# A change to a kernel

A Trainium2 kernel in raw Bass. Each change is traced through the code before it is run; then its result is given, and at the end why.

## The inputs

From the reference program:

~~~python
D_MODEL = 1024
BATCH = 1
SEQ = 1024
DEPTH = 1
DEC_BATCH = 8
DEC_SEQ = 4
PAST_LEN = 2048
PAGE_SIZE = 128
A_HEADS = 4
A_DK = 128
A_DV = 128
A_WIDTH = A_HEADS * A_DK
A_CHUNK = 64
ATT_GROUPS = ((128, 1), (512, 4), (2048, 16))
N_GROUPS = 3
G_HEADS = 4
HEAD_DIM = 128
ATT_WIDTH = N_GROUPS * G_HEADS * HEAD_DIM
ATT_BLOCK = 128
ROT_DIM = HEAD_DIM // 4
ROPE_THETA = 500000.0
SPLITS = (A_WIDTH, 2 * A_WIDTH, 3 * A_WIDTH, 4 * A_WIDTH,
          4 * A_WIDTH + ATT_WIDTH, 4 * A_WIDTH + 2 * ATT_WIDTH, 4 * A_WIDTH + 3 * ATT_WIDTH)
IN_COLS = 4 * A_WIDTH + 3 * ATT_WIDTH + 2 * D_MODEL
P_HEADS = 8
N_KEYS = 128
N_EXPERTS = N_KEYS * N_KEYS
P_QDIM = 256
P_HALF = P_QDIM // 2
P_TOPK = 16
P_BLOCK = 256
EPS = 1e-6
kernel_name = "hgrn2_dilated_window_peer_adaln_step"
_drawn_inputs = setup_inputs
def setup_inputs(seed: int = 0) -> dict:
    key = jax.random.key(seed)
    ks = iter(jax.random.split(key, 32))
    nrm = lambda shape, scale: jax.random.normal(next(ks), shape, jnp.float32) * scale
    gain = lambda shape: 1.0 + nrm(shape, 0.02)
    D = D_MODEL
    return {
        "x_prompt": nrm((BATCH, SEQ, D), 1.0),
        "x_sample": nrm((DEC_BATCH, DEC_SEQ, D), 1.0),
        "cache_kv_g1": nrm((DEPTH, DEC_BATCH, 2, G_HEADS, min(ATT_GROUPS[0][0], PAST_LEN), HEAD_DIM), 1.0),
        "cache_kv_g2": nrm((DEPTH, DEC_BATCH, 2, G_HEADS, min(ATT_GROUPS[1][0], PAST_LEN), HEAD_DIM), 1.0),
        "cache_kv_g3": nrm((DEPTH, DEC_BATCH, 2, G_HEADS, min(ATT_GROUPS[2][0], PAST_LEN), HEAD_DIM), 1.0),
        "state_hgrn": nrm((DEPTH, DEC_BATCH, A_HEADS, A_DK, A_DV), 1.0),
        "c_prompt": nrm((BATCH, D), 1.0),
        "c_sample": nrm((DEC_BATCH, D), 1.0),
        "w_ada": nrm((DEPTH, D, 6 * D), 0.5 * D ** -0.5),
        "b_ada": nrm((DEPTH, 6 * D), 0.02),
        "norm1_w": gain((DEPTH, D)),
        "norm2_w": gain((DEPTH, D)),
        "w_in": nrm((DEPTH, D, IN_COLS), D ** -0.5),
        "lb_logits": nrm((DEPTH + 1, A_WIDTH), 0.5),
        "hgrn_norm_w": gain((DEPTH, A_DV)),
        "q_norm_w": gain((DEPTH, HEAD_DIM)),
        "k_norm_w": gain((DEPTH, HEAD_DIM)),
        "w_branch_a": nrm((DEPTH, A_WIDTH, D), A_WIDTH ** -0.5),
        "w_branch_b": nrm((DEPTH, G_HEADS * HEAD_DIM, D), (G_HEADS * HEAD_DIM) ** -0.5),
        "w_out": nrm((DEPTH, D, D), D ** -0.5),
        "peer_wq": nrm((DEPTH, D, P_HEADS * P_QDIM), D ** -0.5),
        "peer_qn_w": gain((DEPTH, P_QDIM)),
        "peer_k1": nrm((DEPTH, P_HEADS, N_KEYS, P_HALF), P_HALF ** -0.5),
        "peer_k2": nrm((DEPTH, P_HEADS, N_KEYS, P_HALF), P_HALF ** -0.5),
        "peer_u": nrm((DEPTH, N_EXPERTS, D), D ** -0.5),
        "peer_v": nrm((DEPTH, N_EXPERTS, D), P_HEADS ** -0.5),
    }
def setup_inputs(seed=0):
    import zlib
    import numpy as np
    out = dict(_drawn_inputs(seed))
    spreads = {}
    factors = {'cache_kv_g1': 5.8,
     'cache_kv_g2': 5.959,
     'cache_kv_g3': 6.173,
     'norm1_w': 3.011,
     'norm2_w': 20.1,
     'hgrn_norm_w': 8.0,
     'q_norm_w': 8.0,
     'k_norm_w': 4.031,
     'peer_qn_w': 22.854}
    for name, (base, spread) in spreads.items():
        noise = np.random.default_rng([zlib.crc32(name.encode()), seed]).standard_normal(out[name].shape)
        drawn = base * np.exp(spread * noise) if base else spread * noise
        out[name] = __import__('jax').numpy.asarray(drawn.astype(out[name].dtype))
    for name, factor in factors.items():
        out[name] = (out[name] * factor).astype(out[name].dtype)
    return out
~~~

## The kernel

This version passes the check below. Parts that the changes do not touch are left out, as marked.

~~~python
import numpy as np
import concourse.bass as bass
from concourse import mybir
from contextlib import ExitStack
from dataclasses import dataclass
F32 = mybir.dt.float32
F32R = mybir.dt.float32r
U32 = mybir.dt.uint32
I32 = mybir.dt.int32
ALU = mybir.AluOpType
ACT = mybir.ActivationFunctionType
AX_X = mybir.AxisListType.X
P = 128
D = 1024
DC = D // P
SEQ = 1024
DEC_B, DEC_T, PAST = 8, 4, 2048
S_TOK = DEC_B * DEC_T
TOK = SEQ + S_TOK
# ... lines 20 to 28 left out
PH, TOPK, N_KEYS = 8, 16, 128
# ... lines 30 to 40 left out
class Span:
# ... lines 42 to 47 left out
    split: bool
    @property
    def tiles(self):
        out = [(k, P, self.first + k * P) for k in range(min(self.count, BLOCK) // P)]
        if self.samples:
            out.append((len(out), S_TOK, SEQ))
# ... lines 54 to 67 left out
def consts_phase(nc, sem, const):
    block_ready = sem("const_parts")
    with nc.Block() as block:
        @block.gpsimd
        def _(pool):
# ... lines 73 to 80 left out
            nc.gpsimd.iota(const["iota16"][:], pattern=[[1, TOPK]], base=0, channel_multiplier=0,
# ... lines 82 to 89 left out
class InWeights:
# ... lines 91 to 107 left out
        sp = self.nc.sync
# ... lines 109 to 111 left out
    def split(self, n, half):
# ... lines 113 to 116 left out
class Modulation:
# ... lines 118 to 143 left out
        sp = self.nc.sync
# ... lines 145 to 148 left out
        sp = self.nc.sync
# ... lines 150 to 152 left out
        sp = self.nc.sync
# ... lines 154 to 182 left out
    def sp(self, t):
        if t + 2 < MOD_BLOCKS:
            self.load(t + 2)
        if t + 1 < MOD_BLOCKS:
            self.load_bias(t + 1)
        if t - 2 >= MOD_FIRST:
            self.store(t - 2)
        if t == self.TURNS - 1:
            self.stored_until(MOD_BLOCKS)
    def pool(self, t):
        pass
# ... lines 194 to 198 left out
    def act(self, t):
        if t < MOD_BLOCKS:
            self.copy(t)
    def dve(self, t):
        if t - 1 >= MOD_FIRST and t - 1 < MOD_BLOCKS:
            self.rows(t - 1)
def opening_phase(nc, ph, span, const, x, modulation, in_weights, n_hi, n_lo, x_rows):
# ... lines 206 to 223 left out
    cols_done, gains_ready, moved, split = sem("gain_cols_done"), sem("gains_ready"), sem("n_moved"), sem("n_split")
# ... lines 225 to 253 left out
    def _(pool):
        in_weights.split(0, 0)
        in_weights.split(0, 1)
# ... lines 257 to 275 left out
    def _(pe):
# ... lines 277 to 281 left out
        def turn(n):
# ... lines 283 to 299 left out
        for n in range(N):
            turn(n)
# ... lines 302 to 357 left out
        sp, mod = self.nc.sync, self.mod
# ... lines 359 to 404 left out
def norm_phase(nc, ph, span, beside, const, gains, n_hi, n_lo, src_rows, held, keep_rows, peer_weights=None):
# ... lines 406 to 451 left out
    def _(act):
# ... lines 453 to 462 left out
        for n, w, at in tiles:
            if n + 1 < N:
                measure(n + 1)
            if not span.split:
# ... lines 467 to 470 left out
    def _(dve):
# ... lines 472 to 497 left out
        for n, w, at in tiles:
            if n + 1 < N:
                normalize(n + 1)
            if span.split:
# ... lines 502 to 540 left out
        self.nc, self.span, self.n_hi, self.n_lo, self.dram = nc, span, n_hi, n_lo, dram
# ... lines 542 to 550 left out
        self.before = len(column_blocks(BLOCK)) - self.BLOCKS
    def load(self, k, half):
        sp = self.nc.sync
# ... lines 554 to 556 left out
    def sp(self, t):
        sp = self.nc.sync
        if t in (1, 8):
            self.load(3, t // 8)
        u = t - 2
        if 0 <= u < self.UNITS:
            sp.wait_ge(self.staged, u + 1)
            row = T_GATE + u * P
            sp.dma_start(self.dram["h_t"][row:row + P, self.span.first:self.span.first + BLOCK], self.stage[:, u % 2, :]).then_inc(self.stored[u % 2], 16)
        if t == self.TURNS - 1:
            for s in range(2):
                sp.wait_ge(self.stored[s], 16 * (self.UNITS // 2))
# ... lines 569 to 593 left out
    def act(self, t):
        u = t - 1
        if 0 <= u < self.UNITS:
            act = self.nc.scalar
            act.wait_ge(self.unit_done, u + 1)
            at_least(act, self.stored[u % 2], 16 * (u // 2))
            act.copy(self.stage[:, u % 2, :], self.acc[:, u % 2, :]).then_inc(self.staged, 1)
def project_phase(nc, ph, span, beside, const, n_hi, n_lo, split_weights, ahead, x, consts, dram):
# ... lines 602 to 607 left out
    if span.split:
# ... lines 609 to 620 left out
    raw_in = split_weights.raw_in if span.split else [sem("in_w0_loaded"), sem("in_w1_loaded")]
# ... lines 622 to 629 left out
    W_SLOTS = GateBlocks.SLOTS if span.split else 2
    COST = 3.0 if span.split else 3.7
# ... lines 632 to 644 left out
    def _(sp):
        def load(n):
            if n >= (LOADED if span.split else len(blocks)):
                return
            if not span.split:
# ... lines 650 to 653 left out
        load(1 if span.split else 0)
        sp.dma_start(weights[:, 0, :], x["q_norm_w"].broadcast_to([P, DH])).then_inc(consts_in, 16)
        sp.dma_start(weights[:, 1, :], x["k_norm_w"].broadcast_to([P, DH])).then_inc(consts_in, 16)
        for n, w, at in tiles:
            for h in range(P // w):
                sp.dma_start(rot[h * w:(h + 1) * w, n].rearrange("p a b -> p (a b)"), consts["rot"][at:at + w, :]).then_inc(consts_in, 16)
        for n, (_, kind, to) in enumerate(blocks):
            load(n + (2 if span.split else 1))
            for u, s, r, (at, t0, k, cost) in numbered(n):
                sp.wait_ge(staged[s], r + 1)
                if kind == "T":
                    sp.dma_start(dram["h_t"][to + at * P:to + (at + 1) * P, span.first + t0:span.first + t0 + k],
                                 stage[:, s, 0:k]).then_inc(stored[s], 16)
                elif k == S_TOK:
                    for h in range(NH):
                        sp.dma_start(dram["qk" if kind == "QK" else "h_r"][t0:t0 + k, to + h * DH:to + (h + 1) * DH],
                                     stage[h * k:(h + 1) * k, s, 0:DH]).then_inc(stored[s], 16)
                else:
                    sp.dma_start(dram["qk" if kind == "QK" else "h_r"][t0:t0 + k, to:to + WB], stage[0:k, s, 0:WB]).then_inc(stored[s], 16)
                beside.sp(cost)
        if span.split:
            load(len(blocks) + 2)
            for half in range(2):
                sp.wait_ge(raw_in[half], 16 * LOADED)
        for s in range(SLOTS):
            sp.wait_ge(stored[s], stores_in(s, first[-1]))
    @block.gpsimd
    def _(pool):
        def split(n, half):
            if n >= SPLIT or not span.split:
                return
            at_least(pool, unit_done, first[n - W_SLOTS + 1] if n >= W_SLOTS else 0)
            split_weights.split(n, half)
        split(1, 0)
        split(1, 1)
        for n in range(len(blocks)):
            split(n + 2, 0)
            for j, (_, _, _, cost) in enumerate(units_of[n]):
                if j == len(units_of[n]) // 2:
                    split(n + 2, 1)
                beside.pool(cost)
    @block.scalar
    def _(act):
# ... lines 697 to 702 stand in the diff
                    for h in range(heads):
                        ins = nc.scalar.activation(square[:, h, :], acc[:, s, h * DH:(h + 1) * DH], ACT.Square,
                                                   accum_out=sums[:, s, h:h + 1])
                    order.link(ins)
                    nc.scalar.activation(roots[:, s, 0:heads], sums[:, s, 0:heads], ACT.Sqrt, bias=const["eps"][:],
                                         scale=1.0 / DH).then_inc(roots_done, 1)
                else:
# ... lines 710 to 716 stand in the diff
        link = order.link
        done = 0
# ... lines 719 to 724 stand in the diff
                    heads = 1 if k == S_TOK else NH
                    link(nc.vector.reciprocal(roots[:, s, 0:heads], roots[:, s, 0:heads]))
                    at_least(dve, stored[s], stores_in(s, r))
                    for h in range(heads):
                        cols = slice(h * DH, (h + 1) * DH)
                        ins = nc.vector.scalar_tensor_tensor(out=stage[:, s, cols], in0=acc[:, s, cols], scalar=roots[:, s, h:h + 1],
                                                             in1=weights[:, to // (G * WIDTH), :], op0=ALU.mult, op1=ALU.mult)
                    link(ins)
                    by_head = stage[:, s, 0:heads * DH].rearrange("p (h d) -> p h d", d=DH)
                    x1, x2 = by_head[:, :, 0:HALF_ROT], by_head[:, :, HALF_ROT:ROT]
                    cos = rot[:, tile, 0, :].unsqueeze(1).broadcast_to([P, heads, HALF_ROT])
                    sin = rot[:, tile, 1, :].unsqueeze(1).broadcast_to([P, heads, HALF_ROT])
                    nc.vector.tensor_tensor(turns[:, 0, 0:heads], x1, cos, ALU.mult)
                    nc.vector.tensor_tensor(turns[:, 1, 0:heads], x2, sin, ALU.mult)
                    nc.vector.tensor_tensor(turns[:, 2, 0:heads], x1, sin, ALU.mult)
# ... lines 740 to 746 stand in the diff
            b = n % W_SLOTS
            if span.split:
                pe.wait_ge(split_done, 2 * (n + 1))
            else:
                pe.wait_ge(raw_in[b], 16 * (n // 2 + 1))
            for u, s, r, (at, t0, k, cost) in numbered(n):
                at_least(pe, staged[s], r)
                for c in range(DC):
                    if sample_unit(kind, k):
                        for h in range(NH):
                            ins = nc.tensor.matmul(acc[h * k:(h + 1) * k, s, 0:DH], n_hi[:, c, at * P:at * P + k], w_all[:, b, c, h * DH:(h + 1) * DH],
                                                   start=(c == 0), stop=(c == DC - 1))
                        continue
                    for j, (w_part, n_part) in enumerate(terms):
                        start, stop = c == 0 and j == 0, c == DC - 1 and j == len(terms) - 1
                        if kind == "T":
                            ins = nc.tensor.matmul(acc[:, s, 0:k], w_part[b][:, c, at * P:(at + 1) * P],
                                                   n_part[:, c, t0:t0 + k], start=start, stop=stop)
                        else:
                            ins = nc.tensor.matmul(acc[0:k, s, 0:WB], n_part[:, c, at * P:at * P + k], w_part[b][:, c, :],
                                                   start=start, stop=stop)
                ins.then_inc(unit_done, 1)
                beside.pe(cost)
def hgrn_phase(nc, ph, span, beside, const, x, consts, dram, state, bounds, head_w, o_a, new_state_p, new_state_s):
    sb, psum, sem = ph.sb, ph.psum, ph.sem
    tiles = span.tiles
    N = len(tiles)
    N_P = len(span.full)
    f_raw, q_in, g_in = sb("f_raw", [P, 2, HEADS, P]), sb("q_in", [P, 2, HEADS, P]), sb("g_in", [P, 2, HEADS, P])
    v_in = sb("v_in", [P, 2, WIDTH])
    forget, key, logf = sb("forget", [P, HEADS, P]), sb("key", [P, HEADS, P]), sb("logf", [P, HEADS, P])
    both = lambda name: [sb(f"{name}{k}", [P, HEADS, P]) for k in range(2)]
    e_in, e_q, e_out, e_k = both("cum"), both("cum_mid"), both("cum_end"), both("e_k")
    decay = sb("decay", [P, 2, HEADS * DEC_B])
    k_rows = sb("k_rows", [P, HEADS, P])
    attn = sb("attn", [P, HEADS, P])
    nil = sb("nil", [CHUNK, BLOCK], mybir.dt.bfloat16)
    square, root, rstd = key, forget, forget
    normed = logf
    reset = sb("chunk_reset", [P, P])
    causal = sb("chunk_causal", [P, HEADS, P], I32)
    if span.samples:
        attn_s = sb("attn_s", [S_TOK, HEADS, S_TOK])
# ... lines 790 to 819 left out
    def cost(n):
        return 30.0 if n < N_P else 40.0
    @block.sync
    def _(sp):
# ... lines 824 to 857 left out
        for n, w, at in tiles:
            if n:
                load_rows(n + 1)
            beside.sp(cost(n) * (0.2 if w == S_TOK else 0.4))
            if w == S_TOK:
                for b in range(DEC_B):
                    sp.wait_ge(s_row, b + 1)
                    sp.dma_start(st_out[:, b * HEADS:(b + 1) * HEADS, :], state_out[:, b % 2]).then_inc(state_stored[b % 2], 16)
                    beside.sp(cost(n) * 0.075)
            else:
                for c in range(N_CH):
                    beside.sp(cost(n) * 0.1)
            load_raw(n + 2)
            beside.sp(cost(n) * 0.2)
# ... lines 872 to 879 left out
    def _(pool):
        beside.gap("pool", 4)
        beside.head("pool", 2)
        for n, w, at in tiles:
            beside.pool(cost(n) * (0.2 if w == S_TOK else 0.4))
            if w == S_TOK:
                for b in range(DEC_B):
                    beside.pool(cost(n) * 0.075)
            else:
                for c in range(N_CH):
                    beside.pool(cost(n) * 0.1)
            beside.pool(cost(n) * 0.2)
            beside.gap("pool", 1)
    @block.scalar
    def _(act):
# ... lines 895 to 931 left out
        for n, w, at in tiles:
            gates_in(n + 1)
            beside.act(cost(n) * (0.2 if w == S_TOK else 0.4))
            if w == S_TOK:
                silus(n)
                for b in range(DEC_B):
                    beside.act(cost(n) * 0.075)
            else:
                logs(n + 1)
                beside.act(cost(n) * 0.1)
                beside.act(cost(n) * 0.1)
                exps(n + 1)
                silus(n)
                for c in range(2, N_CH):
                    beside.act(cost(n) * 0.1)
# ... lines 947 to 952 left out
            beside.act(cost(n) * 0.2)
            beside.gap("act", 1)
    @block.vector
    def _(dve):
# ... lines 957 to 1027 left out
        for n, w, at in span.full:
# ... lines 1029 to 1033 left out
            beside.dve(cost(n) * 0.4)
            for c in range(N_CH):
# ... lines 1036 to 1048 left out
                beside.dve(cost(n) * 0.1)
            head_norm(n, s, P)
            beside.dve(cost(n) * 0.2)
        if span.samples:
# ... lines 1053 to 1057 left out
            beside.dve(cost(n) * 0.2)
# ... lines 1059 to 1061 left out
            for b in range(DEC_B):
# ... lines 1063 to 1071 left out
                beside.dve(cost(n) * 0.075)
            head_norm(n, s, S_TOK)
            beside.dve(cost(n) * 0.2)
    @block.tensor
    def _(pe):
# ... lines 1077 to 1100 left out
        for n, w, at in span.full:
# ... lines 1102 to 1107 left out
            beside.pe(cost(n) * 0.4)
# ... lines 1109 to 1112 left out
            for c in range(N_CH):
# ... lines 1114 to 1122 left out
                beside.pe(cost(n) * 0.1)
# ... lines 1124 to 1128 left out
            beside.pe(cost(n) * 0.2)
            beside.gap("pe", 1)
        if span.samples:
# ... lines 1132 to 1136 left out
            beside.pe(cost(n) * 0.2)
# ... lines 1138 to 1144 left out
            for b in range(DEC_B):
# ... lines 1146 to 1151 left out
                beside.pe(cost(n) * 0.075)
# ... lines 1153 to 1156 left out
            beside.pe(cost(n) * 0.2)
# ... lines 1158 to 1165 left out
def attention_tiles(span):
    def window(n):
        return lambda t: [(slice(0, P), t[n * P:(n + 1) * P, :])]
    def stream(r, n):
        return lambda t: [(slice(0, P), t[0:SEQ, :].rearrange("(i r) c -> r i c", r=GROUPS[1][1])[r][n * P:(n + 1) * P])]
    def four(m, n):
        return lambda t: [(slice(e * S_TOK, (e + 1) * S_TOK),
                           t[0:SEQ, :].rearrange("(i r) c -> r i c", r=GROUPS[2][1])[m * RES + e][n * S_TOK:(n + 1) * S_TOK])
# ... lines 1174 to 1184 left out
def attention_phase(nc, ph, span, beside, const, consts, dram, past_keys, q_s, s_rows):
# ... lines 1186 to 1222 left out
    def _(sp):
# ... lines 1224 to 1251 left out
        if pairs:
            sp.dma_start(q_rows[:], qk[SEQ:TOK, 0:NQ]).then_inc(q_rows_in, 16)
# ... lines 1254 to 1281 left out
    def _(pe):
        ident = const["ident"]
        turns = [0]
        def turn(srcs):
# ... lines 1286 to 1290 left out
        def score(j):
# ... lines 1292 to 1296 left out
            turn(lambda h: q_raw[:, s, h * DH:(h + 1) * DH])
            for e in range(k):
                turn(lambda h: k_raw[:, s, e, h * DH:(h + 1) * DH])
# ... lines 1300 to 1304 left out
        def sum_values(j):
# ... lines 1306 to 1308 left out
            for e in range(k):
                turn(lambda h: masked[:, s, h, e, :])
# ... lines 1311 to 1440 left out
def attention_constants():
# ... lines 1442 to 1451 left out
    pos = np.concatenate([np.arange(SEQ), np.tile(PAST + np.arange(DEC_T), DEC_B)]).astype(np.float32)
# ... lines 1453 to 1464 left out
def merge_phase(nc, ph, span, beside, const, past_values, consts, dram, q_s, s_rows, o_b, branch_weights):
# ... lines 1466 to 1507 left out
    def _(sp):
# ... lines 1509 to 1522 left out
        if span.samples:
            sp.dma_start(k_rows[:], dram["qk"][SEQ:TOK, NQ * DH:]).then_inc(rows_in, 16)
            sp.dma_start(mask[:].rearrange("p a b -> p (a b)"), consts["mask_sample"]).then_inc(consts_in, 16)
            sp.dma_start(v_new[:].rearrange("p a b -> p (a b)"), dram["h_r"][SEQ:TOK, R_V:R_V + G * WIDTH]).then_inc(consts_in, 16)
# ... lines 1527 to 1701 left out
def branch_phase(nc, ph, span, beside, const, x, dram, o_a, o_b, mix, new_kv_p, new_kv_s, weights, out_weights):
# ... lines 1703 to 1741 left out
    def _(act):
        n_kv = 0
        def store_kv(kg, kv):
            keep = min(GROUPS[kg][0], SEQ)
            table, at = (dram["qk"], (G + kg) * WIDTH) if kv == 0 else (dram["h_r"], R_V + kg * WIDTH)
            cols = table[:, at:at + WIDTH]
            act.dma_start(new_kv_p[kg][0, 0, kv].rearrange("h t d -> t h d"),
                          cols[SEQ - keep:SEQ].rearrange("t (h d) -> t h d", h=HEADS)).then_inc(kv_stored, 16)
            for h in range(HEADS):
                act.dma_start(new_kv_s[kg][0, :, kv, h],
                              cols[SEQ:TOK, h * DH:(h + 1) * DH].rearrange("(b t) d -> b t d", b=DEC_B)).then_inc(kv_stored, 16)
# ... lines 1753 to 1863 left out
def query_phase(nc, ph, span, beside, const, x, dram, n_hi, n_lo, next_gains, weights):
# ... lines 1865 to 1871 left out
    UNITS = 2 * PH
# ... lines 1873 to 1875 left out
    if span.split:
# ... lines 1877 to 1895 left out
    C_Q = (3 if span.split else 7.0) * DC * sum(max(0.11, k * 0.00046) for _, k in pieces)
# ... lines 1897 to 1899 left out
    def heads(query, norm, rest, after):
        query(0, 0)
        query(0, 1)
        for h in range(PH):
            if h + 1 < PH:
                query(h + 1, 0)
            norm(h)
            if h + 1 < PH:
# ... lines 1908 to 1911 left out
    def _(sp):
        def load_w(u):
            if 1 < u < UNITS:
                if span.split:
# ... lines 1916 to 1919 left out
        def load_keys(h):
            if h < PH:
                at_least(sp, key_turned, h - 1)
                weights.load_keys(h)
        def query(h, j):
            load_w(2 * h + j + (2 if span.split else 1))
# ... lines 1926 to 1928 left out
        def rest(h):
            for n, w, at in tiles:
                sp.wait_ge(score_copied, h * N + n + 1)
                if w == P:
                    for e in range(2):
                        row = ((at // 64 + e) * PH + h) * 64
                        sp.dma_start(dram["scores"][row:row + 64, :], stage[e * 64:(e + 1) * 64, n, :]).then_inc(stored[n], 16)
                else:
                    row = SEQ * PH + h * S_TOK
# ... lines 1938 to 1943 left out
        for n in range(N):
            sp.wait_ge(stored[n], 16 * stores[n] * PH)
    @block.gpsimd
    def _(pool):
        order = Order(pool, split_own)
        def split(u):
            if u >= UNITS or not span.split:
# ... lines 1951 to 1956 left out
        def query(h, j):
            split(2 * h + j + 1)
# ... lines 1959 to 1962 left out
        split(0)
        heads(query, lambda h: None, rest, lambda h: beside.after_head("pool", h))
    @block.tensor
    def _(pe):
        def query(h, j):
# ... lines 1968 to 1974 left out
            if span.split:
# ... lines 1976 to 2038 left out
    def _(act):
# ... lines 2040 to 2048 left out
        def norm(h):
# ... lines 2050 to 2056 left out
            if h + 1 < PH:
# ... lines 2058 to 2062 left out
class Alone:
    def pe(self, us):
        pass
    dve = act = pool = sp = pe
    def pace(self, much):
        pass
    def scores_stored(self, wait):
        pass
    def after_head(self, name, h):
        pass
    def gap(self, name, turns):
        pass
    def head(self, name, turns):
        pass
class InGaps(Alone):
    def __init__(self, other):
        self.turn = {"pe": other.pe, "act": other.act, "pool": other.pool, "sp": other.sp}
        self.taken = {name: 0 for name in self.turn}
    def gap(self, name, turns):
        for _ in range(turns):
            self.turn[name](self.taken[name])
            self.taken[name] += 1
class Opening(Alone):
# ... lines 2086 to 2091 left out
    def __init__(self, experts):
        self.experts = experts
        self.turn = {"pe": experts.pe, "dve": experts.dve, "act": experts.act, "pool": experts.pool, "sp": self.sp_turn}
        self.passed = {name: 0 for name in self.turn}
        self.taken = {name: 0 for name in self.turn}
    def scores_stored(self, wait):
        self.wait_scores = wait
    def sp_turn(self, i):
        if i in self.HEADS_READ:
            self.wait_scores(self.HEADS_READ[i])
        self.experts.sp(i)
    def take(self, name, until):
        while self.taken[name] < until:
            self.turn[name](self.taken[name])
            self.taken[name] += 1
    def point(self, name):
        at = self.passed[name]
        self.passed[name] += 1
        if name == "dve" and 0 <= at - self.PICK_POINT < len(self.PICKS):
            for s, step in self.PICKS[at - self.PICK_POINT]:
                self.experts.pick(0, s, step)
        if at >= self.TURN_POINT:
            self.take(name, at - self.TURN_POINT + 1)
    def pe(self, us):
        self.point("pe")
    def dve(self, us):
        self.point("dve")
    def act(self, us):
        self.point("act")
    def pool(self, us):
        self.point("pool")
    def sp(self, us):
        self.point("sp")
    def after_head(self, name, h):
        if h == self.PICKS_FROM and name == "sp":
            self.wait_scores(2)
            self.experts.sp_start()
        if h == self.PICKS_FROM and name == "dve":
            self.experts.dve_start()
        if h == self.PICKED and name == "act":
            self.experts.act_start()
        if h == self.PICKED and name == "dve":
            for s in range(2):
                self.experts.pick(0, s, 5)
        if h == self.PICKED and name == "pool":
            self.experts.pool_start()
# ... lines 2138 to 2151 stand in the diff
        pass
    def pace(self, much):
        self.much = much
    def head(self, name, turns):
        self.take(name, self.turn[name], turns / (self.much * self.rate))
    def take(self, name, turn, us):
        self.due[name] += us * self.much * self.rate
        while self.taken[name] < min(self.until, int(self.due[name] + 1e-3)):
            turn(self.taken[name])
            self.taken[name] += 1
    def pe(self, us):
        self.take("pe", self.other.pe, us)
    def dve(self, us):
        self.take("dve", self.other.dve, us)
    def act(self, us):
# ... lines 2167 to 2174 stand in the diff
DOTS = 4
DIAGS = 4
TILE_PARTS = PH // 2 * TOPK
N_GROUPS = (SEQ // P) * PH // 2 + 1
N_PARTS = N_GROUPS * TOPK
# ... lines 2180 to 2186 stand in the diff
        more = MORE_FROM <= part <= MORE_TO
        if part == MORE_FROM:
            free.insert(0, PART_SLOTS)
        elif part == MORE_TO + 1:
            free.remove(PART_SLOTS)
        slot = free.pop(0)
        free.append(slot)
        out.append((slot, list(had.setdefault(slot, [])), part - LEAD - (1 if more else 0)))
        had[slot].append(part)
    return out
class Experts:
    def __init__(self, nc, keep, bank, const, x, dram, y_p, y_s):
        self.nc, self.const, self.x, self.dram, self.y_p, self.y_s = nc, const, x, dram, y_p, y_s
        sem = lambda name: nc.alloc_semaphore(name="expert_" + name)
        self.ring = keep("uv_ring", [P, PART_SLOTS * 2, 2 * D])
        self.n2 = keep("n2_pairs", [P, 2, 2, D])
        self.x1 = self.gate = None
        self.diag = keep("diag", [P, DIAGS, 2, 64])
        self.halves, self.fold = keep("half_pattern", [P, 64]), keep("fold_pattern", [P, S_TOK])
        self.score_pair = keep("score_pair", [P, 2, 2, N_KEYS])
        self.score_rest = keep("score_rest", [P, 2, N_KEYS])
        self.best_val, self.best_idx = keep("best_val", [P, 2, TOPK]), keep("best_idx", [P, 2, TOPK], U32)
        self.best_idx_f = keep("best_idx_f", [P, 2, TOPK])
        self.cand, self.cand_rest = keep("cand", [P, TOPK, TOPK]), keep("cand_rest", [P, TOPK, TOPK])
        self.top_val = keep("top_val", [P, TOPK])
        self.sel, self.sel_halves = keep("sel", [P, TOPK], U32), keep("sel_halves", [P, 2, TOPK], U32)
        self.sel_halves_f = keep("sel_halves_f", [P, 2, TOPK])
        self.onehot = keep("onehot", [P, 2, TOPK, TOPK])
        self.picked = keep("picked", [P, 2, TOPK])
        self.top, self.less_max = keep("top_now", [P, 2, TOPK]), keep("less_max", [P, 2])
        self.raised, self.den = keep("raised", [P, 2, TOPK]), keep("den", [P, 2])
        self.prob = keep("pick_prob", [P, 2, TOPK, 2])
        self.idx = keep("pick_idx", [P, 2, 2, TOPK], U32)
        self.dots = keep("dots_now", [P, DOTS, 2])
        self.cube, self.tanh = keep("gelu_cube", [P, 2]), keep("gelu_tanh", [P, 2])
        self.share = keep("pick_share", [P, 2])
        self.weight = keep("pick_weight", [P, 2])
        self.acc = bank("expert_acc", [P, 2, 512])
        self.landed = [sem(f"landed{k}") for k in range(PART_SLOTS * 2 + 2)]
        self.slots, self.more, self.fetched = ring_slots(), None, 0
        self.scores_in = [sem("scores0_in"), sem("scores1_in")]
        self.scores_used, self.tops_ready, self.exps_ready, self.picks_ready = sem("scores_used"), sem("tops_ready"), sem("exps_ready"), sem("picks_ready")
        self.dots_ready, self.prob_ready = sem("dots_ready"), sem("prob_ready")
        self.diag_ready, self.part_free = sem("diag_ready"), sem("part_free")
        self.n2_in, self.x1_in, self.gate_in = sem("n2_in"), sem("x1_in"), sem("gate_in")
        self.scaled, self.y_ready, self.y_stored = sem("sum_scaled"), sem("y_ready"), sem("y_stored")
        self.pattern_ready, self.dve_own, self.act_own = sem("pattern_ready"), sem("dve_own"), sem("act_own")
        self.dve_order, self.act_order = Order(nc.vector, self.dve_own), Order(nc.scalar, self.act_own)
        self.lag = 2
        self.weighed = self.summed = 0
    @staticmethod
    def first_pick(q):
        return 4 if q in AS_WRITTEN else 1
    def rows_of(self, part, s):
        slot = self.slots[part][0]
        return self.ring[:, 2 * slot + s] if slot < PART_SLOTS else self.more[:, s]
    def landed_of(self, part, s):
        return self.landed[2 * self.slots[part][0] + s]
    def hold_rows(self, keep):
        self.x1 = keep("expert_x1", [P, D])
        self.gate = keep("expert_gate", [P, D])
    @staticmethod
    def of_tile(part):
        return min(part // TILE_PARTS, LAST_TILE)
# ... lines 2251 to 2256 stand in the diff
        sp = self.nc.sync
        row = SEQ * PH + s * P if q == N_GROUPS - 1 else ((q // 4 * 2 + s) * PH + q % 4 * 2) * 64
        at_least(sp, self.scores_used, 2 * (q - 1) + s + 1)
        sp.dma_start(self.score_pair[:, s].rearrange("p a b -> p (a b)"), self.dram["scores"][row:row + P, :]).then_inc(self.scores_in[s], 16)
    def load_n2(self, tile):
        sp = self.nc.sync
        at_least(sp, self.dots_ready, self.tile_end(tile - 2) if tile >= 2 else 0)
        for s in range(2):
            if tile < LAST_TILE:
                at = tile * P + s * 64
                for e in range(2):
                    sp.dma_start(self.n2[e * 64:(e + 1) * 64, tile % 2, s, :], self.dram["n2"][at:at + 64, :]).then_inc(self.n2_in, 16)
            else:
                for e in range(2):
                    h = e * 2 + s
                    sp.dma_start(self.n2[h * S_TOK:(h + 1) * S_TOK, tile % 2, 0, :], self.dram["n2"][SEQ:TOK, :]).then_inc(self.n2_in, 16)
    def load_x1(self, tile):
        sp = self.nc.sync
        at_least(sp, self.y_stored, 16 * tile)
        if tile < LAST_TILE:
            sp.dma_start(self.x1[:], self.dram["x1"][tile * P:(tile + 1) * P, :]).then_inc(self.x1_in, 16)
        else:
            sp.dma_start(self.x1[0:S_TOK, :], self.dram["x1"][SEQ:TOK, :]).then_inc(self.x1_in, 16)
    def load_gate(self, tile):
        sp = self.nc.sync
        at_least(sp, self.y_ready, tile)
        if tile == 0:
            sp.dma_start(self.gate[:], self.dram["mod"][0:1, 5 * D:6 * D].broadcast_to([P, D])).then_inc(self.gate_in, 16)
        elif tile == LAST_TILE:
            for b in range(DEC_B):
                sp.dma_start(self.gate[b * DEC_T:(b + 1) * DEC_T, :],
                             self.dram["mod"][b + 1:b + 2, 5 * D:6 * D].broadcast_to([DEC_T, D])).then_inc(self.gate_in, 16)
    def store_y(self, tile):
        sp = self.nc.sync
        sp.wait_ge(self.y_ready, tile + 1)
        if tile < LAST_TILE:
            sp.dma_start(self.y_p[tile * P:(tile + 1) * P, :], self.x1[:]).then_inc(self.y_stored, 16)
        else:
            sp.dma_start(self.y_s, self.x1[0:S_TOK, :]).then_inc(self.y_stored, 16)
    def sp_start(self):
        for s in range(2):
            self.load_scores(0, s)
        self.load_n2(0)
# ... lines 2300 to 2306 stand in the diff
            self.load_n2(tile + 1)
        if i == FIRST_ROWS:
            self.load_x1(0)
            self.load_gate(0)
        if tile and k == 4:
            self.store_y(tile - 1)
        if tile and k == 5 and tile <= LAST_TILE:
            self.load_x1(tile)
            if tile == LAST_TILE:
                self.load_gate(tile)
    def sp_end(self):
        self.store_y(LAST_TILE)
        self.nc.sync.wait_ge(self.y_stored, 16 * (LAST_TILE + 1))
    def pool(self, i):
        while self.fetched < N_PARTS and self.slots[self.fetched][2] <= i:
            self.fetch(self.fetched)
            self.fetched += 1
    def fetch(self, part):
        pool = self.nc.gpsimd
        q, k = divmod(part, TOPK)
        before = self.slots[part][1]
        if k == 0:
            pool.wait_ge(self.picks_ready, 2 * (q + 1))
        if before:
            pool.wait_ge(self.part_free, before[-1] + 1)
        for s in range(2):
            pool.indirect_dma_start(self.rows_of(part, s), None, self.x["peer_uv"][0],
                                    bass.IndirectOffsetOnAxis(ap=self.idx[:, q % 2, s, k:k + 1], axis=0)).then_inc(self.landed_of(part, s), 16)
    def pool_start(self):
        self.pool(-1)
    def pick(self, q, s, step):
        dve, link = self.nc.vector, self.dve_order.link
        pair = self.score_pair[:, s]
        best_val, best_idx, rest = self.best_val, self.best_idx, self.score_rest
        if step < 2:
            j = step
            if j == 0:
                dve.wait_ge(self.scores_in[s], 16 * (q + 1))
            link(dve.max(best_val[:, j, 0:8], pair[:, j, :]))
            dve.max_index(best_idx[:, j, 0:8], best_val[:, j, 0:8], pair[:, j, :])
            link(dve.match_replace(rest[:, j, :], best_val[:, j, 0:8], pair[:, j, :], LOWEST))
            link(dve.max(best_val[:, j, 8:16], rest[:, j, :]))
            link(dve.max_index(best_idx[:, j, 8:16], best_val[:, j, 8:16], rest[:, j, :]))
            if j == 1:
                dve.tensor_copy(self.best_idx_f[:], best_idx[:]).then_inc(self.scores_used, 1)
        elif step == 2:
            link(dve.tensor_tensor(self.cand[:], best_val[:, 0, :].unsqueeze(2).broadcast_to([P, TOPK, TOPK]),
                                   best_val[:, 1, :].unsqueeze(1).broadcast_to([P, TOPK, TOPK]), ALU.add))
# ... lines 2355 to 2362 left out
        elif step == 3:
# ... lines 2364 to 2366 left out
            for j in range(2):
                ins = dve.tensor_tensor(self.onehot[:, j], self.sel_halves_f[:, j].unsqueeze(2).broadcast_to([P, TOPK, TOPK]),
                                        self.const["iota16"][:].unsqueeze(1).broadcast_to([P, TOPK, TOPK]), ALU.is_equal)
            link(ins)
            for j in range(2):
                ins = dve.tensor_tensor(self.onehot[:, j], self.onehot[:, j],
                                        self.best_idx_f[:, j].unsqueeze(1).broadcast_to([P, TOPK, TOPK]), ALU.mult)
# ... lines 2374 to 2378 left out
        else:
# ... lines 2380 to 2382 left out
            at_least(dve, self.diag_ready, (q - 1) * TOPK)
# ... lines 2384 to 2400 left out
    def dve(self, i):
        dve = self.nc.vector
        ended = min(i - self.lag - 1, N_PARTS - 1)
        if ended >= 0 and i - self.lag == self.tile_end(self.of_tile(ended)):
            self.residual(self.of_tile(ended))
        if i >= N_PARTS:
            return
        tile = self.of_tile(i)
        if i % TILE_PARTS == 0:
            dve.wait_ge(self.n2_in, 16 * 4 * (tile + 1))
        at_least(dve, self.diag_ready, i - DOTS + 1)
        for s in range(2):
            dve.wait_ge(self.landed_of(i, s), 16 * (len(self.slots[i][1]) + 1))
            row = self.rows_of(i, s)[:, 0:D]
            ins = dve.scalar_tensor_tensor(out=row, in0=row, scalar=1.0, in1=self.n2[:, tile % 2, s if tile < LAST_TILE else 0, :],
                                           op0=ALU.mult, op1=ALU.mult, accum_out=self.dots[:, i % DOTS, s:s + 1])
        ins.then_inc(self.dots_ready, 1)
        q, r = divmod(i, TOPK)
        r -= self.first_pick(q + 1)
        if q + 1 < N_GROUPS and 0 <= r < 12:
            self.pick(q + 1, r // 6, r % 6)
# ... lines 2422 to 2430 left out
    def weigh(self, part):
        act, link = self.nc.scalar, self.act_order.link
        q, k = divmod(part, TOPK)
# ... lines 2434 to 2453 left out
    def act(self, i):
        q, r = divmod(i, TOPK)
        r -= self.first_pick(q + 1)
        if q + 1 < N_GROUPS and r in (3, 9):
            self.exps(q + 1, r // 6)
        while self.weighed < min(i - self.lag + 2, N_PARTS):
            self.weigh(self.weighed)
            self.weighed += 1
    def pe(self, i):
        while self.summed < min(i - self.lag + 1, N_PARTS):
            self.sum_part(self.summed)
            self.summed += 1
    def sum_part(self, part):
        pe = self.nc.tensor
        tile = self.of_tile(part)
        first, last = part == tile * TILE_PARTS, part + 1 == self.tile_end(tile)
        pe.wait_ge(self.diag_ready, part + 1)
        if first:
            at_least(pe, self.y_ready, tile)
        for c in range(2):
            for s in range(2):
                rows = self.rows_of(part, s)[:, D + c * 512:D + (c + 1) * 512]
                if tile < LAST_TILE:
                    ins = pe.matmul(self.acc[s * 64:(s + 1) * 64, c, :], self.diag[:, part % DIAGS, s, :], rows, start=first, stop=last)
                else:
                    ins = pe.matmul(self.acc[0:S_TOK, c, :], self.diag[:, part % DIAGS, s, 0:S_TOK], rows,
                                    start=first and s == 0, stop=last and s == 1)
        ins.then_inc(self.part_free, 1)
def experts_rest(nc, ph, experts, begin):
    block = ph.block()
    end = N_PARTS + TAIL
    experts.lag = 1
    @block.sync
    def _(sp):
        for i in range(begin, end):
            experts.sp(i)
        experts.sp_end()
    @block.gpsimd
    def _(pool):
        for i in range(begin, end):
            experts.pool(i)
    @block.vector
    def _(dve):
        for i in range(begin, end):
            experts.dve(i)
    @block.scalar
    def _(act):
        for i in range(begin, end):
            experts.act(i)
    @block.tensor
    def _(pe):
        for i in range(begin, end):
# ... lines 2506 to 2515 stand in the diff
        self.held = []
    def sb(self, name, shape, dt=F32):
        return self.ctx.enter_context(self.nc.sbuf_tensor(name + self.tag, shape, dt))
    def psum(self, name, shape):
        return self.ctx.enter_context(self.nc.psum_tensor(name + self.tag, shape, F32))
    def sem(self, name, start=0):
        self.held.append(self.nc.alloc_semaphore(name=name + self.tag))
        if start:
            self.nc.sync.sem_inc(self.held[-1], start)
        return self.held[-1]
    def block(self):
        return self.ctx.enter_context(self.nc.Block(no_gpsimd_drain=self.busy))
def build(nc, x, consts, outs):
    y_p, y_s, kv1_p, kv2_p, kv3_p, state_p, kv1_s, kv2_s, kv3_s, state_s = outs
    scratch = lambda name, shape: nc.dram_tensor(name, shape, F32, kind="Internal").ap()
    dram = {
        "mod": scratch("mod", [1 + DEC_B, 6 * D]),
        "h_t": scratch("h_t", [T_GATE + 2 * D, TOK]),
        "h_r": scratch("h_r", [TOK, R_V + G * WIDTH]),
        "qk": scratch("qk_rows_dram", [TOK, 2 * G * WIDTH]),
        "att": scratch("att", [G, SEQ, HEADS * (DH + 2)]),
        "x1": scratch("x1", [TOK, D]),
        "n2": scratch("n2", [TOK, D]),
        "scores": scratch("scores", [TOK * PH, 2 * N_KEYS]),
    }
    x_s = x["x_sample"].rearrange("b t d -> (b t) d")
    x_rows = lambda at, w: x_s if w == S_TOK else x["x_prompt"][0][at:at + P, :]
    n2_rows = lambda at, w: dram["n2"][at:at + w, :]
    past_keys = [x[f"past_keys{g}"] for g in range(G)]
    past_values = [x[f"past_values{g}"] for g in range(G)]
    with ExitStack() as whole:
        def phase(run, tag, busy, *args):
            if run in PACE:
                args[1].pace(PACE[run])
            with ExitStack() as ctx:
                ph = Phase(nc, ctx, tag, busy)
                run(nc, ph, *args)
            if ph.held:
                nc.clear_and_free_semaphores(ph.held)
            nc.all_engine_barrier(sem_only=busy)
        keep = lambda name, shape, dt=F32: whole.enter_context(nc.sbuf_tensor(name, shape, dt))
        bank = lambda name, shape: whole.enter_context(nc.psum_tensor(name, shape, F32))
        const = {"ident": keep("ident", [P, P]), "zeros": keep("zeros", [P, P]), "ones": keep("ones", [P, P]),
                 "eps": keep("eps", [P, 1]), "gelu_a": keep("gelu_a", [P, 1]), "iota16": keep("iota16", [P, TOPK]),
# ... lines 2560 to 2563 left out
        def front(span, beside, busy, opening, first_gains):
# ... lines 2565 to 2570 left out
            def both(ctx, name, side="left"):
                if span.split:
                    return held(ctx, name + "_hi", [P, DC, T], F32R, side), held(ctx, name + "_lo", [P, DC, T], F32R, side)
                return held(ctx, name + "_all", [P, DC, T], F32, side), None
            with ExitStack() as late:
                with ExitStack() as early:
                    with ExitStack() as gated:
# ... lines 2578 to 2602 left out
                        if span.split:
# ... lines 2604 to 2628 left out
                with ExitStack() as last:
# ... lines 2630 to 2642 left out
                    phase(query_phase, tag, True, span, opening() if opening else beside, const, x, dram, n_hi, n_lo, coming, peer_weights)
# ... lines 2644 to 2649 left out
        def opening():
            later.append(Experts(nc, keep, bank, const, x, dram, y_p[0], y_s.rearrange("b t d -> (b t) d")))
# ... lines 2652 to 2654 left out
        beside = Beside(later[0], FRONT_PARTS, FRONT_US, Opening.TURNS)
        front(SPANS[1], beside, True, None, first_gains)
        assert all(n == FRONT_PARTS for n in beside.taken.values()), (beside.taken, beside.due)
        phase(experts_rest, "_rest", True, later[0], FRONT_PARTS)
# ... lines 2659 to 2662 left out
OUTPUTS = [(1, SEQ, D), (DEC_B, DEC_T, D)] + [(1, 1, 2, HEADS, min(w, SEQ), DH) for w, _ in GROUPS] + \
# ... lines 2664 to 2691 left out
~~~

## The check

Each version is built for the chip and then run in the instruction-level simulator with its race detector on. The run must end, and the outputs must be finite and agree with the reference within bounds. A version can fail by a data race, a semaphore race, a deadlock, NaN or inf, wrong values, a read of memory that it has not written, or a refusal by the build. The simulator fills memory that was never written with NaN and refuses most reads of bytes that still belong to an earlier tile.

## Change 1, to the kernel above

~~~diff
--- before.py
+++ after.py
@@ -697,6 +697,8 @@
         order = Order(act, act_own)
         for n, (_, kind, _) in enumerate(blocks):
             for u, s, r, (_, _, k, cost) in numbered(n):
+                if not span.split:
+                    beside.act(cost)
                 act.wait_ge(unit_done, u + 1)
                 heads = 1 if k == S_TOK else NH
                 if kind == "QK":
@@ -710,7 +712,8 @@
                     at_least(act, stored[s], stores_in(s, r))
                     part = (slice(0, P), s, slice(0, k if kind == "T" else heads * DH))
                     nc.scalar.copy(stage[part], acc[part]).then_inc(staged[s], 1)
-                beside.act(cost)
+                if span.split:
+                    beside.act(cost)
     @block.vector
     def _(dve):
         order = Order(dve, own)
@@ -719,6 +722,8 @@
         dve.wait_ge(consts_in, 16 * (2 + sum(P // w for _, w, _ in tiles)))
         for n, (_, kind, to) in enumerate(blocks):
             for u, s, r, (tile, _, k, cost) in numbered(n):
+                if not span.split:
+                    beside.dve(cost)
                 if kind == "QK":
                     done += 1
                     dve.wait_ge(roots_done, done)
@@ -740,7 +745,8 @@
                     link(nc.vector.tensor_tensor(turns[:, 3, 0:heads], x2, cos, ALU.mult))
                     nc.vector.tensor_tensor(x1, turns[:, 0, 0:heads], turns[:, 1, 0:heads], ALU.subtract)
                     nc.vector.tensor_tensor(x2, turns[:, 2, 0:heads], turns[:, 3, 0:heads], ALU.add).then_inc(staged[s], 1)
-                beside.dve(cost)
+                if span.split:
+                    beside.dve(cost)
     @block.tensor
     def _(pe):
         for n, (_, kind, _) in enumerate(blocks):
@@ -2138,14 +2144,15 @@
         if h == PH - 1:
             self.take(name, self.TURNS)
 class Beside:
+    FIRST_READ = (SEQ // 2 // P) * PH // 2
     def __init__(self, other, until, us, begun=0):
         self.other, self.until, self.rate = other, until, (until - begun) / us
         self.much = 1.0
         self.due = {name: float(begun) for name in ("pe", "dve", "act", "pool", "sp")}
         self.taken = {name: begun for name in self.due}
-        self.turn = {"pe": other.pe, "dve": other.dve, "act": other.act, "pool": other.pool, "sp": other.sp}
+        self.turn = {"pe": other.pe, "dve": other.dve, "act": other.act, "pool": other.pool, "sp": self.sp_turn}
     def scores_stored(self, wait):
-        pass
+        self.wait_scores = wait
     def after_head(self, name, h):
         pass
     def gap(self, name, turns):
@@ -2167,8 +2174,13 @@
         self.take("act", self.other.act, us)
     def pool(self, us):
         self.take("pool", self.other.pool, us)
+    def sp_turn(self, i):
+        for q in range(self.FIRST_READ, self.FIRST_READ + 2):
+            if i == Experts.scores_at(q):
+                self.wait_scores(2 * (q - self.FIRST_READ + 1))
+        self.other.sp(i)
     def sp(self, us):
-        self.take("sp", self.other.sp, us)
+        self.take("sp", self.sp_turn, us)
 PART_SLOTS = 5
 MORE_FROM, MORE_TO = 33, 125
 LEAD = 2
@@ -2180,7 +2192,7 @@
 LAST_TILE = SEQ // P
 TAIL = 6
 FIRST_ROWS = 40
-AS_WRITTEN = (1, (SEQ // 2 // P) * PH // 2)
+AS_WRITTEN = (1,)
 def ring_slots():
     free, had, out = list(range(PART_SLOTS)), {}, []
     for part in range(N_PARTS):
@@ -2251,6 +2263,9 @@
     @staticmethod
     def tile_end(tile):
         return min((tile + 1) * TILE_PARTS, N_PARTS)
+    @staticmethod
+    def scores_at(q):
+        return (q - 1) * TOPK + (2 if q in AS_WRITTEN else -3)
     def load_scores(self, q, s):
         if q >= N_GROUPS:
             return
@@ -2300,7 +2315,7 @@
     def sp(self, i):
         tile, k = divmod(i, TILE_PARTS)
         for q in range(1, N_GROUPS):
-            if i == (q - 1) * TOPK + (2 if q in AS_WRITTEN else -3):
+            if i == self.scores_at(q):
                 for s in range(2):
                     self.load_scores(q, s)
         if i < N_PARTS and k == TILE_PARTS - 12:
@@ -2506,10 +2521,10 @@
             experts.pe(i)
 SPANS = (Span("_p", 0, 512, ((0, 512),), 512, False, True), Span("_q", 512, 544, ((0, 272), (272, 272)), 512, True, False))
 PACE = {norm_phase: 1.2, project_phase: 1.8, hgrn_phase: 1.5, attention_phase: 1.7, merge_phase: 1.25, branch_phase: 1.2, out_phase: 1.2,
-        query_phase: 0.82}
+        query_phase: 1.215}
 MOD_US = 250.0
-FRONT_PARTS = 246
-FRONT_US = 2039.8
+FRONT_PARTS = 258
+FRONT_US = 2150.06
 class Phase:
     def __init__(self, nc, ctx, tag, busy):
         self.nc, self.ctx, self.tag, self.busy = nc, ctx, tag, busy
~~~

### Trace

1. Hunks in order.
- project_phase act and dve: `beside.act(cost)` and `beside.dve(cost)` move ahead of the unit when `not span.split`; pe, pool and sp calls stay after it.
- Beside: `FIRST_READ`; `scores_stored` now keeps `wait`; `self.turn["sp"]` and `sp` go through the new `sp_turn`, which may wait on `stored` of query_phase.
- `AS_WRITTEN` loses its second member, which alters `first_pick` and the load turn of one group.
- `scores_at` is a new static method, used by `Experts.sp`.
- `PACE[query_phase]` 0.82 to 1.215, `FRONT_PARTS` 246 to 258, `FRONT_US` 2039.8 to 2150.06. No buffer or bank changes.

2. Constants. TOPK = 16 and PH = 8, so `TILE_PARTS` = 64, `N_GROUPS` = 33, `N_PARTS` = 528, LAST_TILE = 8. `FIRST_READ` = (1024//2//128)*8//2 = 16. `scores_at(16)` = 240 - 3 = 237 and `scores_at(17)` = 253; group 16 was formerly loaded at 242.

3. Rate. `begun` is `Opening.TURNS`, whose value is left out. If the rate was meant to stay equal, (258-T)/2150.06 = (246-T)/2039.8 gives T = 24 and 0.1088 turns per microsecond. The 110.26 us growth over 0.395 of pace gives about 279 us of query cost, so about 37 turns at the new pace. The query phase then runs from about turn 221 to 258. This is an estimate from the printed figures.

4. Is `self.wait_scores` set before use, and can SP wait on stores it has not yet issued? `sp_turn` uses it only at turns 237 and 253, both inside the query phase by step 3. The call of `scores_stored` is in left-out lines; `Opening.sp_turn` relies on the same call. Turn 237 runs when due reaches 238, about 46% through the eight heads, and needs `wait_scores(2)`, heads 0 and 1. Turn 253 falls near 89% and needs heads 0 to 3. Their stores come from `rest(h)` well earlier, so a self-wait is not expected.

5. Group addresses: q = 16 reads `(q // 4 * 2 + s) * PH + q % 4 * 2` with q % 4 = 0, heads 0 and 1; q = 17 gives heads 2 and 3. The counts 2 and 4 match. The completion wait before the load is what the Trainium skill's DMA page asks for a DMA that reads what an earlier DMA wrote.

6. Picks. `first_pick(16)` is now 1, so `pick(16)` runs at turns 241 to 252. It waits `scores_in`, loaded at 237. The load waits `scores_used` up to 32; pick 15 runs at turns 225 to 236, and its s = 1, step 1 is turn 232. Pool fetches part 256 at turn 254 (`part - LEAD`, since 256 lies outside MORE) and waits `picks_ready` 34, after turn 252. This order holds. `pick(17)` begins at dve turn 257, after sp turn 253.

7. Does moving act and dve turns ahead of their unit close a cycle? DVE turn i waits `landed` of part i, fetched at pool turn i - 2 (i - 3 inside MORE), which waits `part_free` of about part i - 5 (i - 6 inside MORE), summed at pe turn i - 3 (i - 4 inside MORE). With a unit cost of about 3.7 us for a T unit and about twice that for a full R or QK unit, pace 1.8 and 0.1088, such a unit carries about 0.7 to 1.4 turns, so pe turn i - 3 follows a unit about two to four earlier. Act's `weigh` of part i - 1 needs dots of dve turn i - 1, also earlier. `roots_done` of unit u comes after act's turns, and dve's turns precede its wait on it. No cycle appears from the printed lines.

8. n2 for tile 4: `load_n2(tile + 1)` at k = 52 of tile 3 is turn 244, within the query phase, after the norm phase writing `dram["n2"]`. DVE turn 256 is the first of tile 4 and waits `n2_in` 16*4*5. That is new inside the front, but the load is issued twelve turns earlier.

9. Where does the boundary fall against the end of tile 3? `tile_end(3)` = 256. In `dve`: `ended = min(i - self.lag - 1, N_PARTS - 1)` and `i - self.lag == self.tile_end(self.of_tile(ended))`. The front uses `self.lag = 2`; `experts_rest` sets `experts.lag = 1`. No other printed line sets lag.
- Tiles 0 to 2 with lag 2: residual at i = 66, 130, 194. All in the front.
- Tile 3 with lag 2: i = 258. The front stops at `until` = 258, and the assert fixes `taken` at 258, so the last front turn is 257: i - lag = 255, ended = 254, no match.
- experts_rest starts at `begin` = 258 with lag 1: i - lag = 257, ended = 256, `of_tile` = 4, `tile_end(4)` = 320. No match.
With lag 1 the match would have been i = 257, already past. So `residual(3)` is never issued. At the old boundary 246 the rest part reached i = 257 with lag 1 and matched.

10. Does another path make up for it? PE, Pool and act use running counters: `self.summed` and `self.weighed` are `while` loops and catch up across the change of lag. At front turn 257 PE sums through part 255; at rest turn 258 it takes 256 and 257. Only the residual test is an equality on i - lag. Its body is left out, but `store_y` waits `y_ready` for `tile + 1`, so one count per tile is expected from it.

11. Consequence. At rest turn 258 PE enters `sum_part(256)` with `first` true and tile = 4: `at_least(pe, self.y_ready, tile)` needs 4, while residuals 0, 1 and 2 give 3. The next residual in program order is tile 4's, at dve i = 321. Before that, dve waits `diag_ready` and `landed`; ring slots are refilled only after `part_free`, which PE no longer raises. DVE stalls on `landed` within a few parts, so `y_ready` never reaches 4. SP also hangs at turn 260 (`k == 4`) in `store_y(3)`, waiting for `y_ready` 4.

12. Weighing. The score waits and moved calls close on the printed order. The lost `residual(3)` does not depend on timing: it is fixed when the instructions are issued, and PE, DVE, Pool and SP then stand still. Wrong values in tile 3 would need the run to finish, which it cannot. The forecast is a hang.

Verdict before the run: it deadlocks (chance of passing: 5 in 100).

### Result

The version deadlocked.

~~~text
DeadlockException: Deadlock detected!
simulate(): machine quiescent with 54 timeline(s) still parked — deadlock:
  core 0 I-25620: parked on SemWait { wait: SyncWait { sync_type: semaphore, id: 163, ant_name: Some("expert_y_ready"), wait_mode: sem_ge_imm, wait_value: Some(4), wait_reg: None }, receive_overhead_ns: 0 }
  core 0 I-25742: parked on SemWait { wait: SyncWait { sync_type: semaphore, id: 158, ant_name: Some("expert_part_free"), wait_mode: sem_ge_imm, wait_value: Some(257), wait_reg: None }, receive_overhead_ns: 8 }
  core 0 I-27678: parked on SemWait { wait: SyncWait { sync_type: semaphore, id: 137, ant_name: Some("expert_landed0"), wait_mode: sem_ge_imm, wait_value: Some(800), wait_reg: None }, receive_overhead_ns: 7 }
  core 0 I-30795: parked on SemWait { wait: SyncWait { sync_type: semaphore, id: 158, ant_name: Some("expert_part_free"), wait_mode: sem_ge_imm, wait_value: Some(257), wait_reg: None }, receive_overhead_ns: 8 }
[cut]
~~~

## Trying a fix

Step 9 found it; step 11 gives the wait. `expert_y_ready` 4 is the lost `residual(3)`; `expert_part_free` 257 needs part 256 summed; `expert_landed0` 800 is a fiftieth landing. The message is cut. A counter, as `summed` has, keeps boundary 258 and survives the lag change.

~~~diff
--- before.py
+++ after.py
@@ -2246,5 +2246,5 @@
         self.dve_order, self.act_order = Order(nc.vector, self.dve_own), Order(nc.scalar, self.act_own)
         self.lag = 2
-        self.weighed = self.summed = 0
+        self.weighed = self.summed = self.closed_tiles = 0
     @staticmethod
     def first_pick(q):
@@ -2416,7 +2416,7 @@
     def dve(self, i):
         dve = self.nc.vector
-        ended = min(i - self.lag - 1, N_PARTS - 1)
-        if ended >= 0 and i - self.lag == self.tile_end(self.of_tile(ended)):
-            self.residual(self.of_tile(ended))
+        while self.closed_tiles <= LAST_TILE and self.tile_end(self.closed_tiles) <= i - self.lag:
+            self.residual(self.closed_tiles)
+            self.closed_tiles += 1
         if i >= N_PARTS:
             return
~~~

At rest turn 258, `tile_end(3)` = 256 is at most 257, so `residual(3)` is issued before part 258's dots. PE has summed through 255 and waits at 256 for `y_ready` 4. Other tiles keep their turns: 66, 130 and 194 before the boundary, then 321 up to 529. No buffer or count changes. The remaining risk is a fault in the moved score reads or later parts that the hang hid. Chance of passing: 88 in 100.

The patched version passed the check.

The run confirms that a counted residual survives the change of lag; the patched version was not run on a chip. The patch cures the fault: tile 3's residual is issued at turn 258, and change 1 stays whole. Its own lines hold no wait. The body of `residual` is left out, so its waits and its increment of `y_ready` are not shown; the passing run, in which only the issue of `residual(3)` differs, bears the increment out. Another place to mend is `experts_rest`, where the lag drops.

## Why change 1 failed

An event issued by equality on `i - self.lag` needs that difference to take every tile end. When lag drops from 2 to 1 between turns, the difference rises by two and one value is skipped. The earlier boundary, 246, skipped 244, which ends no tile.

The rule comes from the code. On a chip the wait would equally be unsatisfiable, which the Trainium skill lists as a cause of hangs.

The trace in hindsight. The trace reached the real cause. Step 9 decided it, by running the equality on both sides of the boundary with the two lags; steps 10 and 11 showed that the other engines' running counters do not replace the missing residual. Step 3's phase cost and the value 24 are inferred, since `Opening.TURNS` and most of `query_phase` are left out; steps 4 and 7 lean on that and on estimated turns per unit. The patched version keeps the score waits, the moved calls and the pace, so in the simulator those doubts close. The trace named no second fault, and the patched version showed none.

To carry over. When a change moves the turn at which a software pipeline switches its lag, or alters either lag or the values tested, evaluate every equality test on turn minus lag at the last turn before and the first turn after, to see that no tile's event is skipped or issued twice.
